# A change to a kernel

A Trainium2 kernel in raw Bass. Each change is traced through the code before it is run; then its result is given, and at the end why.

## The inputs

From the reference program:

~~~python
D_MODEL = 1024
BATCH = 1
SEQ = 512
DEPTH = 2
HEAD_DIM = 64
BLOCK = 128
EPS = 1e-6
NEG = -1e30
A_HEADS = 4
A_QK_DIM = 2 * HEAD_DIM
A_V_DIM = 2 * HEAD_DIM
B_HEADS = 8
B_KV_HEADS = 2
B_HALF_WINDOW = 128
C_PATTERNS = ((128, 1), (512, 4), (2048, 16))
C_HEADS_PER_GROUP = 4
C_HEADS = C_HEADS_PER_GROUP * len(C_PATTERNS)
D_HEADS = 12
D_Q_LORA = 384
D_KV_LORA = 256
D_NOPE = 64
D_ROPE = 32
D_V = 64
ROPE_THETA = 10000.0
NUM_BUCKETS = 32
MAX_DISTANCE = 1024
N_BIAS_HEADS = A_HEADS + B_HEADS
D_FF = -(-8 * D_MODEL // (3 * 256)) * 256
AB_IN = A_HEADS * (2 * A_QK_DIM + A_V_DIM) + (B_HEADS + 2 * B_KV_HEADS) * HEAD_DIM
AB_OUT = A_HEADS * A_V_DIM + B_HEADS * HEAD_DIM
CD_IN = 3 * C_HEADS * HEAD_DIM + D_Q_LORA + D_KV_LORA + D_ROPE
CD_OUT = C_HEADS_PER_GROUP * HEAD_DIM + D_HEADS * D_V
kernel_name = 'hybrid_diff_swa_dilated_mla_encoder'
_drawn_inputs = setup_inputs
def setup_inputs(seed: int = 0) -> dict:
    key = jax.random.key(seed)
    ks = jax.random.split(key, 24)
    f = jnp.float32
    ne = (DEPTH + 1) // 2
    no = DEPTH // 2
    def w(k, shape, fan_in):
        return jax.random.normal(k, shape, f) * fan_in ** -0.5
    def gain(k, shape):
        return 1.0 + 0.05 * jax.random.normal(k, shape, f)
    return {
        'x': jax.random.normal(ks[0], (BATCH, SEQ, D_MODEL), f),
        'bias_table': 0.3 * jax.random.normal(ks[1], (NUM_BUCKETS, N_BIAS_HEADS), f),
        'attn_norm': gain(ks[2], (DEPTH, D_MODEL)),
        'ffn_norm': gain(ks[3], (DEPTH, D_MODEL)),
        'final_norm': gain(ks[4], (D_MODEL,)),
        'ab_w_in': w(ks[5], (ne, D_MODEL, AB_IN), D_MODEL),
        'ab_lambda_q1': 0.1 * jax.random.normal(ks[6], (ne, HEAD_DIM), f),
        'ab_lambda_k1': 0.1 * jax.random.normal(ks[7], (ne, HEAD_DIM), f),
        'ab_lambda_q2': 0.1 * jax.random.normal(ks[8], (ne, HEAD_DIM), f),
        'ab_lambda_k2': 0.1 * jax.random.normal(ks[9], (ne, HEAD_DIM), f),
        'ab_subln': gain(ks[10], (ne, A_V_DIM)),
        'ab_sink': 0.5 * jax.random.normal(ks[11], (ne, B_HEADS), f),
        'ab_w_o': w(ks[12], (ne, AB_OUT, D_MODEL), AB_OUT),
        'cd_w_in': w(ks[13], (no, D_MODEL, CD_IN), D_MODEL),
        'cd_q_norm': gain(ks[14], (no, D_Q_LORA)),
        'cd_w_q_b': w(ks[15], (no, D_Q_LORA, D_HEADS * (D_NOPE + D_ROPE)), D_Q_LORA),
        'cd_kv_norm': gain(ks[16], (no, D_KV_LORA)),
        'cd_w_kv_b': w(ks[17], (no, D_KV_LORA, D_HEADS * (D_NOPE + D_V)), D_KV_LORA),
        'cd_w_o': w(ks[18], (no, CD_OUT, D_MODEL), CD_OUT),
        'ffn_w_gate': w(ks[19], (DEPTH, D_MODEL, D_FF), D_MODEL),
        'ffn_w_up': w(ks[20], (DEPTH, D_MODEL, D_FF), D_MODEL),
        'ffn_w_down': w(ks[21], (DEPTH, D_FF, D_MODEL), D_FF),
    }
def setup_inputs(seed=0):
    import zlib
    import numpy as np
    out = dict(_drawn_inputs(seed))
    spreads = {}
    factors = {'ab_lambda_q1': 3.417,
     'ab_lambda_k2': 8.0,
     'ab_sink': 8.0,
     'cd_q_norm': 8.0,
     'cd_kv_norm': 6.124}
    for name, (base, spread) in spreads.items():
        noise = np.random.default_rng([zlib.crc32(name.encode()), seed]).standard_normal(out[name].shape)
        drawn = base * np.exp(spread * noise) if base else spread * noise
        out[name] = __import__('jax').numpy.asarray(drawn.astype(out[name].dtype))
    for name, factor in factors.items():
        out[name] = (out[name] * factor).astype(out[name].dtype)
    return out
~~~

## The kernel

This version passes the check below. Parts that the changes do not touch are left out, as marked.

~~~python
import math
from contextlib import ExitStack
import numpy as np
import concourse.bass as bass
from concourse import mybir
F32 = mybir.dt.float32
F32R = mybir.dt.float32r
ALU = mybir.AluOpType
ACT = mybir.ActivationFunctionType
AX = mybir.AxisListType
P = 128
T = 512
DM = 1024
KC = DM // P
TB = T // P
D_FF = 2816
FC = D_FF // P
DOWN_HALF = FC // 2
HD = 64
# ... lines 20 to 25 left out
A_HEADS, B_HEADS = 4, 8
D_HEADS, D_NOPE, D_ROPE = 12, 64, 32
QC, KVC = 3, 2
D_TILES = QC + KVC
# ... lines 30 to 38 left out
U_LAT = U_C + N_C
N_LAT = QC + KVC + 2
U_D = U_LAT + N_LAT
# ... lines 42 to 45 left out
VECS = ((1024, 1, 1 << 20, 0, 4), (512, 1, 128, 4, 8), (384, 1, 64, 0, 4), (256, 4, 64, 4, 4), (256, 4, 127, 8, 4))
# ... lines 47 to 53 left out
def build_program(nc, io):
    with ExitStack() as ctx:
# ... lines 56 to 71 left out
        pn = sb("pn", [P, 2, T])
        tq = sb("tq", [P, 2, T + P])
        bias = sb("bias", [P, 2, 1024])
        og = sb("og", [P, 3, T])
# ... lines 76 to 86 left out
        neg_max = sb("neg_max", [P, 32])
# ... lines 88 to 111 left out
        s_bank = [pb("s0"), pb("s1")]
        t_bank = [pb("t0"), pb("t1")]
# ... lines 114 to 143 left out
        s_ready = sem("s_ready")
        scored = sem("scored")
        shift_ready = sem("shift_ready")
        exp_done = sem("exp_done")
        recip_done = sem("recip_done")
        part_done = sem("part_done")
        p_ready = sem("p_ready")
        t_ready = sem("t_ready")
        pt_hi = sem("pt_hi")
        t_free = sem("t_free")
# ... lines 154 to 191 left out
        def load_unit(sp, u, slot, name=None, first=None, j=None):
            if name is None:
                src, first = unit_source(u)
                at = src[u - first]
                static = True
            else:
                src = io[name]
                at = src[bass.ds(j, 1)].rearrange("a p n -> (a p) n")
                static = False
# ... lines 201 to 203 left out
        def prep_hi(act, u, slot, tiles, half=None):
# ... lines 205 to 209 left out
            act.activation(w_hi[:, slot, 0:n], raw[:, slot, 0:n], ACT.Copy).then_inc(w_hi_done, 1)
        def prep_lo(pool, u, slot, tiles):
            pool.wait_ge(w_hi_done, u + 1)
            n = tiles * P
            pool.tensor_tensor(w_lo[:, slot, 0:n], raw[:, slot, 0:n], w_hi[:, slot, 0:n].bitcast(F32),
                               ALU.subtract).then_inc(w_lo_done, 1)
# ... lines 216 to 241 left out
        def act_chunk(act, k, m, par, gain, with_xg=True, first_two=False):
# ... lines 243 to 245 left out
            if with_xg:
                g = gains[:, gain + m:gain + m + 1] if isinstance(m, int) else gains[:, bass.ds(m + gain, 1)]
                x_m, hi_m = chunk(xT, m), xg_chunk(0, m)
                act.activation(hi_m, x_m, ACT.Copy, scale=g).then_inc(xg_hi_done, 1)
# ... lines 250 to 254 left out
        def chunk(t, m):
            return t[:, m, :] if isinstance(m, int) else t[:, bass.ds(m, 1), :].rearrange("p a t -> p (a t)")
        def xg_chunk(part, m):
            return xg[:, part, m, :] if isinstance(m, int) else xg[:, part, bass.ds(m, 1), :].rearrange("p a t -> p (a t)")
        def dve_chunk_lo(dve, k, m, gain):
            dve.wait_ge(xg_hi_done, 8 * k + m + 1)
            g = gains[:, gain + m:gain + m + 1] if isinstance(m, int) else gains[:, bass.ds(m + gain, 1)]
            dve.scalar_tensor_tensor(xg_chunk(1, m), chunk(xT, m), g, xg_chunk(0, m).bitcast(F32),
                                     ALU.mult, ALU.subtract).then_inc(xg_lo_done, 1)
# ... lines 264 to 280 left out
            return (u // 3) % 2 if u < A_UNITS else (0 if u < U_QB else (u - U_QB) % 2)
        def b_keys(b):
            return max(0, b - 1), min(TB, b + 2)
# ... lines 284 to 290 stand in the diff
        def a_set(h, b):
            return 5 * h + b + 1
        def b_set(n):
            return A_SETS + n + 1
        def sync_program(sp):
# ... lines 296 to 304 left out
            def store_rows(v):
                length, _, _, first, heads = VECS[v]
                src = bass.AP(vec_dram.tensor, first * VEC_LEN + VEC_AT[v], [[VEC_LEN, heads], [0, P], [1, length]])
                dst = bass.AP(rep_dram.tensor, REP_AT[v], [[P * length, heads], [length, P], [1, length]])
                sp.dma_start(dst, src).then_inc(rows_stored[v], 16)
            def load_bias(v, head, slot, width, dst=None):
                length, _, _, first, _ = VECS[v]
                src = bass.AP(rep_dram.tensor, REP_AT[v] + (head - first) * P * length + P - 1,
# ... lines 313 to 323 left out
            for h in range(A_HEADS):
# ... lines 325 to 328 left out
                sp.wait_ge(scored, 8 * (h + 1))
# ... lines 330 to 334 left out
            for e in range(B_HEADS):
                for u in {0: (U_QB + 2, U_QB + 3), 2: (U_WO0,), 4: (U_WO0 + 1,)}.get(e, ()):
                    load_unit(sp, u, u % 2)
                if e + 2 < B_HEADS:
                    sp.wait_ge(scored, 8 * A_HEADS + 4 * (e + 1))
# ... lines 340 to 379 left out
        def pool_qk_lo(pool, i, u, dst):
            pool.wait_ge(qk_hi, i + 1)
            pool.tensor_tensor(dst[1], tq[:, u % 2, 0:T], dst[0].bitcast(F32), ALU.subtract).then_inc(qk_lo, 1)
# ... lines 383 to 385 left out
        def pool_evac_ab(pool, u):
            prep_lo(pool, u + 2, u % 2, KC)
            if kind_ab(u) != "v":
                pool_qk_lo(pool, qk_index(u), u, qk_dst(u))
        def pool_oc_lo(pool, c, src, before=0):
            pool.wait_ge(oc_hi, before + c + 1)
            pool.tensor_tensor(oc[:, 1, c, :], src, oc[:, 0, c, :].bitcast(F32), ALU.subtract).then_inc(oc_lo, 1)
        def pool_ab(pool):
# ... lines 394 to 397 left out
            for h in range(A_HEADS):
                for b in range(TB):
# ... lines 400 to 403 left out
                    if h >= 1 and b == 3:
                        pool_oc_lo(pool, h - 1, og[:, 1, :])
            for n in range(B_STEPS):
# ... lines 407 to 409 left out
                    pool_root(pool, A_HEADS)
                if n == 3:
# ... lines 412 to 419 stand in the diff
            pool_acc_start(pool, k)
            with pool.Fori(0, KC // 2) as i:
                for s in range(2):
                    prep_lo(pool, i * 2 + (u0 + s + 2), (u0 + s) % 2, KC)
# ... lines 424 to 427 left out
        def pool_ffn(pool, layer):
# ... lines 429 to 431 left out
            def hidden_lo(f, par):
                pool.wait_ge(h_hi, f + f0 + 1)
                pool.tensor_tensor(hid_chunk(1, f), pn[:, par, :], hid_chunk(0, f).bitcast(F32),
                                   ALU.subtract).then_inc(h_lo, 1)
            with pool.Fori(0, FC // 2 - 1) as i:
                for par in range(2):
                    f = i * 2 + par
                    prep_lo(pool, f * 2 + (u0 + 2), u0 % 2, KC)
                    prep_lo(pool, f * 2 + (u0 + 3), (u0 + 1) % 2, KC)
                    hidden_lo(f, par)
            for par in range(2):
                f = FC - 2 + par
                tiles = KC if par == 0 else DOWN_HALF
                prep_lo(pool, u0 + 2 * f + 2, u0 % 2, tiles)
                prep_lo(pool, u0 + 2 * f + 3, (u0 + 1) % 2, tiles)
# ... lines 447 to 464 left out
        def scalar_program(act):
# ... lines 466 to 468 left out
            act.dma_start(og[0:NB + 1, 0, :], io["one_hot"][:, VEC_AT[3]:VEC_LEN]).then_inc(consts_loaded, 16)
            act.dma_start(gains[:, :], io["gains"]).then_inc(consts_loaded, 16)
            act.dma_start(sink[:, :], bass.AP(io["sink"].tensor, 0, [[0, P], [1, B_HEADS]])).then_inc(consts_loaded, 16)
            act.dma_start(og[:, 1, 0:4 * HD], bass.AP(io["lambdas"].tensor, 0, [[0, P], [1, 4 * HD]])).then_inc(consts_loaded, 16)
# ... lines 473 to 484 left out
        def act_evac_ab(act, u):
            prep_hi(act, u + 2, u % 2, KC)
            if kind_ab(u) != "v":
                act.wait_ge(proj_t, u + 1)
                act.activation(qk_dst(u)[0], tq[:, u % 2, 0:T], ACT.Copy).then_inc(qk_hi, 1)
# ... lines 490 to 492 left out
        def act_set(act, n, dst, src):
            act.wait_ge(t_ready, n + 1)
            act.activation(dst, src, ACT.Copy).then_inc(pt_hi, 1)
        def bank3(bank, blocks, width=P):
            return bank[:, 0:blocks * width].rearrange("p (a t) -> p a t", a=blocks)
        def act_ab(act):
# ... lines 499 to 501 left out
            for h in range(A_HEADS):
                for b in range(TB):
                    n = 4 * h + b
                    for s in (2 * n, 2 * n + 1):
                        act.wait_ge(scored, s + 1)
# ... lines 507 to 509 left out
                    if b == 0:
                        act_set(act, a_set(h, -1), v_ab[:, h % 2, 0, :, :], bank3(t_bank[a_set(h, -1) % 2], TB))
# ... lines 512 to 515 left out
                    act_set(act, a_set(h, b), pt_ab[:, h % 2, 0, :, b * P:(b + 1) * P], bank3(t_bank[a_set(h, b) % 2], TB))
                    if h >= 1 and b == 3:
                        act_oc_a(act, h - 1)
            for n in range(B_STEPS):
# ... lines 520 to 527 stand in the diff
                        act.wait_ge(pv_done, A_HEADS - 1 + m // 4)
                    act_set(act, b_set(m), pt_ab[:, (m // 4) % 2, 0, ks:ke, b * P:(b + 1) * P],
                            bank3(t_bank[b_set(m) % 2], ke - ks))
                if n < B_TILES:
# ... lines 532 to 537 left out
                    act.activation(sc[:, s % 4, 0:w], sc[:, s % 4, 0:w], ACT.Exp, scale=-1.0,
                                   bias=neg_max[:, s % 8:s % 8 + 1], accum_out=row_sum[:, s % 8:s % 8 + 1])
                    act.activation(sink_exp[:, s % 8:s % 8 + 1], neg_max[:, s % 8:s % 8 + 1], ACT.Exp,
# ... lines 541 to 548 stand in the diff
                    act_evac_ab(act, U_QB + 1 + n // 8)
        def act_o_norm(act, h):
            act.wait_ge(pv_done, h + 1)
            if h >= 1:
                act.wait_ge(oc_lo, h)
            act.activation(og[:, 1, :], o_bank[:, :], ACT.Square)
            act.activation(og[:, 0, :], o_bank[:, :], ACT.Copy).then_inc(o_copied, 1)
        def act_oc_a(act, h):
            act.wait_ge(bc_used, 2 + h)
            act.activation(oc[:, 0, h, :], og[:, 1, :], ACT.Copy).then_inc(oc_hi, 1)
        def act_o_b(act, e):
            act.wait_ge(pv_done, A_HEADS + e + 1)
            if e % 2 == 0:
                act.wait_ge(oc_lo, A_HEADS + e // 2)
            half = e % 2
            act.activation(og[half * HD:(half + 1) * HD, 0, :], o_bank[0:HD, :], ACT.Copy).then_inc(o_copied, 1)
            if half:
                act.wait_ge(o_copied, A_HEADS + e + 1)
                act.activation(oc[:, 0, A_HEADS + e // 2, :], og[:, 0, :], ACT.Copy).then_inc(oc_hi, 1)
        def act_wo(act, layer):
# ... lines 569 to 572 left out
            def panel(m, s):
                prep_hi(act, m + (u0 + 2), (u0 + s) % 2, KC, half_of(m, u0 + 2, s))
                act_chunk(act, k, m, s, gain, first_two=isinstance(m, int) and m < 2)
# ... lines 576 to 583 left out
        def act_ffn(act, layer):
# ... lines 585 to 588 left out
            def hidden(f, par, u, tiles, half=None):
# ... lines 590 to 596 left out
                act.activation(hid_chunk(0, f), pn[:, par, :], ACT.Copy).then_inc(h_hi, 1)
# ... lines 598 to 603 left out
            for par in range(2):
                f = FC - 2 + par
                tiles = KC if par == 0 else DOWN_HALF
# ... lines 607 to 618 left out
            for m in (KC - 2, KC - 1):
                tiles = DOWN_HALF if m == KC - 2 else (KC if layer == 0 else 0)
                down(m, m % 2, u1 + 2 * m + 2, tiles)
        def vector_program(dve):
# ... lines 623 to 632 left out
            dve.scalar_tensor_tensor(lam[:, 4:5], lam[:, 3:4], LAMBDA_INIT, lam[:, 2:3], ALU.subtract, ALU.subtract).then_inc(lam_step, 1)
# ... lines 634 to 661 left out
        def dve_set(dve, n, dst_lo, src, dst_hi):
            dve.wait_ge(pt_hi, n + 1)
            dve.tensor_tensor(dst_lo, src, dst_hi.bitcast(F32), ALU.subtract).then_inc(t_free, 1)
        def score(dve, s, width, bank, bias_ap):
            dve.wait_ge(s_ready, s + 1)
            dve.tensor_tensor_reduce(out=sc[:, s % 4, 0:width], in0=bank[:, 0:width], in1=bias_ap, scale=-1.0, scalar=BIG,
                                     op0=ALU.add, op1=ALU.min, accum_out=neg_max[:, s % 8:s % 8 + 1]).then_inc(scored, 1)
        def dve_ab(dve):
            for u in range(3):
                dve_evac_ab(dve, u)
            for h in range(A_HEADS):
                dve.wait_ge(bias_loaded[h % 2], 16 * (h // 2 + 1))
                for b in range(TB):
                    n = 4 * h + b
                    for s in (2 * n, 2 * n + 1):
                        score(dve, s, T, s_bank[s % 2], bias[:, h % 2, 384 - b * P:384 - b * P + T])
# ... lines 678 to 687 left out
                    if b == 0:
                        k = a_set(h, -1)
                        dve_set(dve, k, v_ab[:, h % 2, 1, :, :], bank3(t_bank[k % 2], TB), v_ab[:, h % 2, 0, :, :])
# ... lines 691 to 694 left out
                    if h >= 1 and b == 2:
                        dve_diag(dve, h, og[:, 2, :])
# ... lines 697 to 700 left out
                    dve_set(dve, k, pt_ab[:, h % 2, 1, :, cols], bank3(t_bank[k % 2], TB), pt_ab[:, h % 2, 0, :, cols])
            for n in range(B_STEPS):
                if n == 0:
# ... lines 704 to 711 stand in the diff
                    ks, ke = b_keys(b)
                    w = (ke - ks) * P
                    head = e // 2 + 4 * (e % 2)
                    c = s % 8
                    if b == 0:
                        dve.wait_ge(bias_loaded[e % 2], 16 * ((A_HEADS + e) // 2 + 1))
                    j0 = (ks - b + 1) * P
                    score(dve, s, w, s_bank[s % 2], bias[:, e % 2, j0:j0 + w])
# ... lines 720 to 733 stand in the diff
                    cols = slice(b * P, (b + 1) * P)
                    dve_set(dve, k, pt_ab[:, (m // 4) % 2, 1, ks:ke, cols], bank3(t_bank[k % 2], ke - ks),
                            pt_ab[:, (m // 4) % 2, 0, ks:ke, cols])
                if n in (12, 20):
                    dve_evac_ab(dve, U_QB + 1 + n // 8)
        def dve_norm_b(dve, n):
            s = 8 * A_HEADS + n
            ks, ke = b_keys(n % 4)
            w = (ke - ks) * P
            c = s % 8
            dve.wait_ge(exp_done, s + 1)
            dve.tensor_tensor(row_sum[:, c:c + 1], row_sum[:, c:c + 1], sink_exp[:, c:c + 1], ALU.add).then_inc(part_done, 1)
# ... lines 746 to 751 stand in the diff
            dve.scalar_tensor_tensor(og[:, 1, :], og[:, 0, :], sub_gain[:, 0:1], m_bank[:, :], ALU.mult,
                                     ALU.mult).then_inc(bc_used, 1)
        def dve_panel(dve, k, m, u_last, bank, gain, with_xg=True):
# ... lines 755 to 772 left out
        def dve_ffn(dve, layer):
# ... lines 774 to 778 left out
            def hidden(f, par, u, first=False):
# ... lines 780 to 814 left out
        def unit_step(pe, u, kc, tiles, bank, rhs, slot, free=None, chunks=None):
# ... lines 816 to 830 left out
        def pe_set(pe, n, src, blocks, identity=None):
            if n >= 2:
                pe.wait_ge(t_free, n - 1)
# ... lines 834 to 836 left out
            mm.then_inc(t_ready, 1)
        def pe_ab(pe):
# ... lines 839 to 847 left out
            for h in range(A_HEADS):
                pe.wait_ge(qk_lo, 2 * h + 2)
                for b in range(TB):
                    n = 4 * h + b
                    for m in range(2):
                        s = 2 * n + m
                        if s >= 2:
                            pe.wait_ge(scored, s - 1)
# ... lines 856 to 858 left out
                        three(pe, s_bank[s % 2][:, :], q[:, 0, cols], q[:, 1, cols], k[:, 0, :], k[:, 1, :],
                              True, True).then_inc(s_ready, 1)
# ... lines 861 to 875 left out
            for n in range(B_STEPS):
                if n == 0:
                    pe.wait_ge(proj_t, U_VB + 1)
                    pe_set(pe, b_set(-1), lambda c: tq[:, U_VB % 2, c * P:(c + 1) * P], TB)
# ... lines 880 to 882 left out
                if n < B_TILES:
# ... lines 884 to 889 left out
                    pe.wait_ge(scored, s - 1)
                    rows, cols, keys = slice(hd * HD, (hd + 1) * HD), slice(b * P, (b + 1) * P), slice(ks * P, ke * P)
                    q, k = q_ab[rows, j % 2], k_ab[rows, 0]
                    three(pe, s_bank[s % 2][:, 0:(ke - ks) * P], q[:, 0, cols], q[:, 1, cols], k[:, 0, keys], k[:, 1, keys],
                          True, True).then_inc(s_ready, 1)
# ... lines 895 to 898 left out
                    wo_tile(pe, 0, m, m, kc)
                if n == 1:
                    pe.wait_ge(o_copied, A_HEADS)
# ... lines 902 to 911 stand in the diff
        AHEAD = [(m, kc) for kcs in (range(KC - 2), (KC - 2,)) for m in range(2) for kc in kcs]
        def wo_ahead_b(n):
            first = B_TILES - 8
            if n < first or n > B_TILES + 2:
                return []
            if n < B_TILES:
                return AHEAD[n - first:n - first + 1]
            return AHEAD[8 + 2 * (n - B_TILES):8 + 2 * (n - B_TILES) + 2]
        def wo_tile(pe, layer, m, s, kc):
            u0 = (U_WO0, U_WO1)[layer]
            k = (1, 3)[layer]
            ahead = isinstance(m, int)
# ... lines 924 to 929 left out
        def pe_pv_a(pe, h):
            pe.wait_ge(t_free, a_set(h, 3) + 1)
# ... lines 932 to 937 left out
        def pe_pv_b(pe, e):
            pe.wait_ge(t_free, b_set(4 * e + 3) + 1)
            pe.wait_ge(o_copied, A_HEADS + e)
            cols = slice((e % 2) * HD, (e % 2 + 1) * HD)
            for kc in (0, 3, 1, 2):
                qs, qe = b_keys(kc)
                mm = three(pe, o_bank[0:HD, qs * P:qe * P], v_ab[:, 0, 0, kc, cols], v_ab[:, 0, 1, kc, cols],
                           pt_ab[:, e % 2, 0, kc, qs * P:qe * P], pt_ab[:, e % 2, 1, kc, qs * P:qe * P], kc == 0, kc == 2)
            mm.then_inc(pv_done, 1)
# ... lines 947 to 996 left out
        C_TILE_LIST = [(c, ti) for c in range(6) for ti in range(c_tiles(c))]
        S_C = 8 * A_HEADS + B_TILES
        S_D = S_C + len(C_TILE_LIST)
# ... lines 1000 to 1008 left out
        SET_D = at
# ... lines 1010 to 1044 left out
        v_d = region(R0 + 4096, 2, 2, TB, HD)
# ... lines 1046 to 1052 left out
        def sp_bias_c(sp, load_bias, e):
# ... lines 1054 to 1056 left out
            if e >= 2:
                sp.wait_ge(scored, S_C + c_last_tile(e - 2) + 1)
            else:
                sp.wait_ge(scored, S_C)
# ... lines 1061 to 1066 left out
        def sp_layer1(sp, load_bias):
# ... lines 1068 to 1077 left out
            sp.wait_ge(scored, S_D)
# ... lines 1079 to 1090 left out
        def pe_layer1(pe):
# ... lines 1092 to 1100 left out
            for t in range(len(C_TILE_LIST)):
# ... lines 1102 to 1106 left out
                pe.wait_ge(scored, s - 1)
# ... lines 1108 to 1116 left out
                mm.then_inc(s_ready, 1)
# ... lines 1118 to 1153 left out
            for kc in range(D_TILES):
                d_step(pe, 0, kc)
            pe.wait_ge(proj_t, PROJ_D + 2)
            pe_set(pe, SET_D, lambda x: tq[:, 1, x * P:(x + 1) * P], TB)
            pe_head_d(pe, 0, 0)
            pe_head_d(pe, 1, 1)
            with pe.Fori(1, D_HEADS // 2 - 2) as i:
                for par in range(2):
                    pe_head_d(pe, i * 2 + par, par)
# ... lines 1163 to 1168 stand in the diff
            for m, kc in AHEAD[9:]:
                wo_tile(pe, 1, m, m, kc)
            pe_pv_d(pe, last, 1)
# ... lines 1172 to 1177 left out
        def pe_pv_c(pe, t):
            c, g, hd, blocks = c_tile(t)
            pe.wait_ge(t_free, c_sets["t", t] + 1)
            pe.wait_ge(o_copied, PV_C + t)
            cols = slice(hd * HD, (hd + 1) * HD)
            v, pt = v_c[:, c % 2], pt_c[t % 2]
            for i, b in enumerate(blocks):
                out = o_bank[0:HD, b * P:(b + 1) * P]
# ... lines 1186 to 1190 left out
        def pe_comb(pe, p, step):
# ... lines 1192 to 1204 left out
            if step < 3:
                for hd in range(2):
                    pe.wait_ge(comb_diag, 6 * p + 2 * step + hd + 1)
                    mm = pe.matmul(m_bank[hd * HD:(hd + 1) * HD, :], ones[:, 0:HD], sc[:, 2 + hd, :], start=True, stop=True)
                mm.then_inc(comb_bc, 1)
        def d_step(pe, h, kc):
            u = h + U_D
            slot = (U_D + (h if isinstance(h, int) else 0)) % 2
            return d_step_at(pe, h, kc, slot)
        def d_step_at(pe, h, kc, slot):
            u = h + U_D
# ... lines 1216 to 1221 left out
            mm = three(pe, g_bank[0 if q else 1][:, :], w_h, w_l, lat[:, 0, kc, :], lat[:, 1, kc, :],
                       kc in (0, QC), kc in (QC - 1, D_TILES - 1))
            if kc == QC - 1:
                mm.then_inc(q_done, 1)
# ... lines 1226 to 1236 stand in the diff
            pe.wait_ge(t_free, n - 1)
            for c in range(blocks):
                mm = pe.transpose(bank[:, c * P:(c + 1) * P], src(c), ident[:, :])
            mm.then_inc(t_ready, 1)
        def d_tile_set(pe, h, par, b):
            pe.wait_ge(p_ready, h * 4 + (AB_TILES + b + 1))
            pe_set_at(pe, set_d(h, b), t_bank[set_d_par(par, b, is_last(h))], lambda x: pn[:, b % 2, x * P:(x + 1) * P], TB)
        def pe_pv_d(pe, h, par):
            pe.wait_ge(t_free, set_d(h, 3) + 1)
            pe.wait_ge(o_copied, h + PV_D)
            for kc in range(TB):
                mm = three(pe, o_bank[0:HD, :], v_d[:, par, 0, kc, :], v_d[:, par, 1, kc, :],
                           pt_d[:, par, 0, kc, :], pt_d[:, par, 1, kc, :], kc == 0, kc == TB - 1)
            mm.then_inc(pv_done, 1)
        def pe_head_d(pe, h, par):
            first, last = isinstance(h, int) and h == 0, is_last(h)
            nslot = (U_D + par + 1) % 2
            pe.wait_ge(qk_lo, h * 2 + (QK_D + 2))
            for b in range(TB):
                s = h * 4 + (S_D + b)
                bank = s_bank[(S_D + b) % 2]
                pe.wait_ge(exp_done, s - 1)
                cols = slice(b * P, (b + 1) * P)
                three(pe, bank[:, :], q_d[:, par, 0, cols], q_d[:, par, 1, cols], k_d[:, par, 0, :], k_d[:, par, 1, :],
                      True, True).then_inc(s_ready, 1)
                if not last:
# ... lines 1263 to 1279 stand in the diff
                j = u - U_C
                act.wait_ge(proj_t, T_AB + j + 1)
                act.activation(qk_dst_c(u)[0], tq_c[j % 2], ACT.Copy).then_inc(qk_hi, 1)
        def qk_dst_c(u):
# ... lines 1284 to 1286 left out
            return k_c[:, slot, 0, HD:HD + T], k_c[:, slot, 1, HD:HD + T]
        def act_layer1(act):
            for j in range(3):
                act_evac_c(act, U_C + j)
            for t in range(len(C_TILE_LIST)):
                c, g, hd, blocks = c_tile(t)
                act.wait_ge(scored, S_C + t + 1)
# ... lines 1294 to 1303 left out
                if C_TILE_LIST[t][1] == 0:
                    act_set(act, c_sets["v", c, 0], v_c[:, c % 2, 0, 0:TB, :], bank3(t_bank[c_sets["v", c, 0] % 2], TB))
                    if g == 0:
                        act_set(act, c_sets["v", c, 1], v_c[:, c % 2, 0, TB, :], t_bank[c_sets["v", c, 1] % 2][:, 0:P])
# ... lines 1308 to 1314 left out
            for c in range(N_LAT):
                u = U_LAT + c
                prep_hi(act, u + 2, u % 2, tiles_of(u + 2))
                if c < QC + KVC:
# ... lines 1319 to 1326 left out
                    act.activation(lat[:, 0, c, :], tq_c[(u - U_C) % 2], ACT.Copy).then_inc(qk_hi, 1)
# ... lines 1328 to 1332 left out
            for slot in range(2):
                ins = act.activation(k_d[:, slot, 0, :], og[:, 1, :], ACT.Copy)
# ... lines 1335 to 1337 left out
            prep_hi(act, U_D + 2, (U_D + 2) % 2, D_TILES)
            act_set(act, SET_D, v_d[:, 0, 0, :, :], bank3(t_bank[SET_D % 2], TB)[:, :, HD:P])
            act_head_d(act, 0, 0)
            act_head_d(act, 1, 1)
            with act.Fori(1, D_HEADS // 2 - 2) as i:
                for par in range(2):
                    act_head_d(act, i * 2 + par, par, i)
# ... lines 1345 to 1350 stand in the diff
            act_wo(act, 1)
            act_ffn(act, 1)
        def lat_sq_dst(c):
            return (sc[:, 1, :], sc[:, 0, :], sc[:, 0, :], og[:, 2, :], og[:, 1, :])[c]
# ... lines 1355 to 1357 left out
        def act_oc_c(act, p):
            act.wait_ge(mix_done, 3 * (p + 1))
            act.activation(oc[:, 0, p, :], mix[:, :], ACT.Copy).then_inc(oc_hi, 1)
        def act_o_c(act, t):
# ... lines 1362 to 1366 left out
            rows = slice(hd * HD, (hd + 1) * HD)
            if g == 0:
                cols = slice(blocks[0] * P, blocks[0] * P + 2 * P)
                act.activation(og[rows, 0, cols], o_bank[0:HD, cols], ACT.Copy).then_inc(o_copied, 1)
            else:
                act.activation(og[rows, g, :].rearrange("p (l s) -> p s l", s=4),
                               o_bank[0:HD, :].rearrange("p (s l) -> p s l", s=4), ACT.Copy).then_inc(o_copied, 1)
        def act_q_d(act, h, par):
            act.wait_ge(proj_t, h * 2 + (PROJ_D + 1))
            act.activation(q_d[:, par, 0, :], tq[:, 0, 0:T], ACT.Copy).then_inc(qk_hi, 1)
        def act_kv_d(act, h, par):
            act.wait_ge(proj_t, h * 2 + (PROJ_D + 2))
            act.activation(k_d[0:HD, par, 0, :], tq[0:HD, 1, 0:T], ACT.Copy).then_inc(qk_hi, 1)
        def act_pt_d(act, h, par, b):
            n = set_d(h, b)
            bank = t_bank[set_d_par(par, b, is_last(h))]
            act.wait_ge(t_ready, n + 1)
            act.activation(pt_d[:, par, 0, :, b * P:(b + 1) * P], bank3(bank, TB), ACT.Copy).then_inc(pt_hi, 1)
        def act_o_d(act, h, par, i=None):
            act.wait_ge(pv_done, h + (PV_D + 1))
            if par == 0:
                act.wait_ge(oc_lo, (10 + h // 2) if isinstance(h, int) else i + 10)
            act.activation(og[par * HD:(par + 1) * HD, 0, :], o_bank[0:HD, :], ACT.Copy).then_inc(o_copied, 1)
            if par:
                act.wait_ge(o_copied, h + (PV_D + 1))
                if isinstance(i, int):
                    dst = oc[:, 0, 2 + i, :]
                else:
# ... lines 1395 to 1430 stand in the diff
                i = qk_index_c(u)
                pool.wait_ge(qk_hi, i + 1)
                hi, lo = qk_dst_c(u)
                pool.tensor_tensor(lo, tq_c[(u - U_C) % 2], hi.bitcast(F32), ALU.subtract).then_inc(qk_lo, 1)
        def pool_layer1(pool):
# ... lines 1436 to 1443 left out
            for c in range(N_LAT):
                u = U_LAT + c
                prep_lo(pool, u + 2, u % 2, tiles_of(u + 2))
# ... lines 1447 to 1451 left out
                if c == 4:
                    pool.wait_ge(lat_sq, 5)
                    pool.wait_ge(lat_acc, 1)
                    pool.tensor_tensor(sc[:, 0, :], og[:, 2, :], og[:, 1, :], ALU.add).then_inc(lat_acc, 1)
                if c < QC + KVC:
                    pool.wait_ge(qk_hi, QK_LAT + c + 1)
                    pool.tensor_tensor(lat[:, 1, c, :], tq_c[(u - U_C) % 2], lat[:, 0, c, :].bitcast(F32),
                                       ALU.subtract).then_inc(qk_lo, 1)
# ... lines 1460 to 1464 left out
            for slot in range(2):
                ins = pool.tensor_tensor(k_d[:, slot, 1, :], og[:, 1, :], k_d[:, slot, 0, :].bitcast(F32), ALU.subtract)
            ins.then_inc(qk_lo, 1)
            pool_root(pool, 8)
            pool_qk_d(pool, 0, 0)
            prep_lo(pool, U_D + 2, (U_D + 2) % 2, D_TILES)
            pool_head_d(pool, 0, 0)
            pool_head_d(pool, 1, 1)
            with pool.Fori(1, D_HEADS // 2 - 2) as i:
                for par in range(2):
                    pool_head_d(pool, i * 2 + par, par, i)
            for h in range(D_HEADS - 4, D_HEADS):
                pool_head_d(pool, h, h % 2)
            pool_oc_lo(pool, D_HEADS // 2 + 1, og[:, 0, :], 8)
# ... lines 1479 to 1481 left out
        def pool_oc_lo_c(pool, p):
            pool_oc_lo(pool, p, mix[:, :], 8)
        def pool_qk_d(pool, h, par):
            pool.wait_ge(qk_hi, h * 2 + (QK_D + 1))
            pool.tensor_tensor(q_d[:, par, 1, :], tq[:, 0, 0:T], q_d[:, par, 0, :].bitcast(F32), ALU.subtract).then_inc(qk_lo, 1)
            pool.wait_ge(qk_hi, h * 2 + (QK_D + 2))
            pool.tensor_tensor(k_d[0:HD, par, 1, :], tq[0:HD, 1, 0:T], k_d[0:HD, par, 0, :].bitcast(F32),
# ... lines 1489 to 1499 stand in the diff
                    pool.wait_ge(oc_hi, i + (8 + 2))
                    dst = oc[:, 1, bass.ds(i + 1, 1), :].rearrange("p a t -> p (a t)")
# ... lines 1502 to 1507 stand in the diff
            if j >= 2 and kind_c(u - 2) != "v":
                dve.wait_ge(qk_lo, qk_index_c(u - 2) + 1)
            scale = HD ** -0.5 if kind_c(u) == "q" else 1.0
            dve.scalar_tensor_tensor(tq_c[j % 2], g_bank[j % 2][:, :], scale, rstd[:, :], ALU.mult, ALU.mult).then_inc(proj_t, 1)
        def dve_comb(dve, p, step):
            if step == 0:
# ... lines 1514 to 1521 left out
                for g in (1, 2):
                    out = nat[:, :].rearrange("p (s g h b) -> p g b s h", s=2, g=3, h=2)[:, g]
                    dve.tensor_reduce(out, picked[:, (g - 1) * HD:g * HD].rearrange("p (c s h b) -> p c s h b", c=TB, s=2, h=2),
                                      AX.X, ALU.add)
                dve.tensor_copy(nat_v[:, :, 0, :], stats[:, :].rearrange("p (r s g x) -> p r s g x", r=2, s=2, g=3)[:, p, :, 0, :]).then_inc(comb_step, 1)
                dve.wait_ge(comb_step, 7 * p + 2)
                dve.tensor_reduce(least[:, 0:8], nat_v[:, 0].rearrange("p g x -> p x g"), AX.X, ALU.min).then_inc(comb_step, 1)
                dve.wait_ge(comb_step, 7 * p + 3)
                w3 = comb_w[:, 0:24].rearrange("p (g x) -> p g x", g=3)
                dve.tensor_tensor(w3, least[:, 0:8].unsqueeze(1).broadcast_to([P, 3, 8]), nat_v[:, 0], ALU.subtract).then_inc(comb_diff, 1)
# ... lines 1532 to 1534 left out
                dve.tensor_reduce(least[:, 8:16], nat_v[:, 0].rearrange("p g x -> p x g"), AX.X, ALU.add).then_inc(comb_step, 1)
# ... lines 1536 to 1549 left out
            if step == 0:
                if p == 1:
                    dve.wait_ge(oc_lo, 9)
                dve.tensor_tensor(mix[:, :], og[:, 0, :], m_bank[:, :], ALU.mult).then_inc(mix_done, 1)
            else:
                dve.tensor_tensor(og[:, step, :], og[:, step, :], m_bank[:, :], ALU.mult).then_inc(mix_part, 1)
                dve.wait_ge(mix_part, 2 * p + step)
                dve.wait_ge(mix_done, 3 * p + step)
                dve.tensor_tensor(mix[:, :], mix[:, :], og[:, step, :], ALU.add).then_inc(mix_done, 1)
        def dve_bias_c(dve, e):
            g, slot = (e // 2) % 3, e % 2
            dve.wait_ge(bias_loaded[slot], 16 * c_bias_count(e))
            if g == 0:
                dve.memset(bias[:, slot, 0:HD], NEG)
                dve.memset(bias[:, slot, 1024 - HD:1024], NEG).then_inc(edges_closed, 1)
                dve.wait_ge(edges_closed, {0: 1, 1: 2, 6: 3, 7: 4}[e])
        def dve_layer1(dve):
# ... lines 1567 to 1577 left out
            for t in range(len(C_TILE_LIST)):
# ... lines 1579 to 1582 left out
                dve.wait_ge(s_ready, S_C + t + 1)
# ... lines 1584 to 1589 left out
                ins.then_inc(scored, 1)
# ... lines 1591 to 1630 left out
            dve.tensor_tensor(og[:, 1, :], tq_c[0], tq_c[1], ALU.add).then_inc(kpe_ready, 1)
# ... lines 1632 to 1638 left out
            dve.wait_ge(pt_hi, SET_D + 1)
            dve.tensor_tensor(v_d[:, 0, 1, :, :], bank3(t_bank[SET_D % 2], TB)[:, :, HD:P], v_d[:, 0, 0, :, :].bitcast(F32),
                              ALU.subtract).then_inc(t_free, 1)
            dve_head_d(dve, 0, 0)
            dve_head_d(dve, 1, 1)
            with dve.Fori(1, D_HEADS // 2 - 2) as i:
                for par in range(2):
                    dve_head_d(dve, i * 2 + par, par)
            for h in range(D_HEADS - 4, D_HEADS):
# ... lines 1648 to 1653 stand in the diff
            dve_ffn(dve, 1)
            n = NORM_AT[4]
            dve_mean(dve, n, DM)
# ... lines 1657 to 1671 left out
        def dve_kv_d(dve, h):
            dve.wait_ge(unit_done, h + (U_D + 1))
            dve.wait_ge(qk_lo, h * 2 + QK_D)
            dve.tensor_tensor(tq[:, 1, 0:T], g_bank[1][:, :], rstd[:, :], ALU.mult).then_inc(proj_t, 1)
        def dve_pt_d(dve, h, par, b):
            n = set_d(h, b)
            bank = t_bank[set_d_par(par, b, is_last(h))]
            cols = slice(b * P, (b + 1) * P)
            dve.wait_ge(pt_hi, n + 1)
            dve.tensor_tensor(pt_d[:, par, 1, :, cols], bank3(bank, TB), pt_d[:, par, 0, :, cols].bitcast(F32),
                              ALU.subtract).then_inc(t_free, 1)
        def dve_norm_d(dve, h, par, b):
            s = h * 4 + (S_D + b)
            n = h * 4 + (AB_TILES + b)
            c = (S_D + 4 * par + b) % 8
# ... lines 1687 to 1717 stand in the diff
        @block.gpsimd
        def _(pool):
            gpsimd_program(pool)
# ... lines 1721 to 1828 left out
~~~

## The check

Each version is built for the chip and then run in the instruction-level simulator with its race detector on. The run must end, and the outputs must be finite and agree with the reference within bounds. A version can fail by a data race, a semaphore race, a deadlock, NaN or inf, wrong values, a read of memory that it has not written, or a refusal by the build. The simulator fills memory that was never written with NaN and refuses most reads of bytes that still belong to an earlier tile. The race detector takes semaphore waits and drains, with what follows from them, as order. Queue order serves between TensorE's matmuls and transposes, except in the row-tile case below; on another engine it does not order a compute instruction's write after an earlier compute instruction's read, whatever the distance. It also counts as data races, when nothing orders them, two engines on one PSUM bank and 32-partition quadrant, reads included; two matmuls from different row tiles of one tiling mode into one bank and quadrant; and two Pool instructions in which different Q7 cores both read or both write the same 16 partitions, the cores being counted from each operand's start partition. A wait on an engine's compute instruction covers its earlier compute instructions. Most reads of SBUF or PSUM bytes last written under another tensor's name are refused, padding included.

## Change 1, to the kernel above

~~~diff
--- before.py
+++ after.py
@@ -284,7 +284,7 @@
         AB_TILES = 4 * A_HEADS + 4 * B_HEADS
         A_SETS = 5 * A_HEADS
         B_TILES = 4 * B_HEADS
-        B_STEPS = B_TILES + 4
+        B_STEPS = B_TILES + 5
         N_PROJ = N_AB + N_C + N_LAT + 2 * D_HEADS
         QK_ALL = QK_AB + 12 + QC + KVC + 1 + 2 * D_HEADS
         ALL_TILES = AB_TILES + TB * D_HEADS
@@ -412,8 +412,8 @@
                     pool_oc_lo(pool, A_HEADS - 1, og[:, 1, :])
                 if n in (12, 20):
                     pool_evac_ab(pool, U_QB + 1 + n // 8)
-                if n >= 11 and n % 8 == 3:
-                    pool_oc_lo(pool, A_HEADS + (n - 11) // 8, og[:, 0, :])
+                if n >= 12 and n % 8 == 4:
+                    pool_oc_lo(pool, A_HEADS + (n - 12) // 8, og[:, 0, :])
         def pool_wo(pool, layer):
             k = (1, 3)[layer]
             u0 = (U_WO0, U_WO1)[layer]
@@ -520,8 +520,8 @@
                 if n == 0:
                     act_set(act, b_set(-1), v_ab[:, 0, 0, :, :], bank3(t_bank[b_set(-1) % 2], TB))
                     act_evac_ab(act, U_QB + 1)
-                if 2 <= n < B_TILES + 2:
-                    m = n - 2
+                if 3 <= n < B_TILES + 3:
+                    m = n - 3
                     b = m % 4
                     ks, ke = b_keys(b)
                     if b == 0:
@@ -541,8 +541,8 @@
                                    bias=sink[:, head:head + 1]).then_inc(exp_done, 1)
                 if n == 0:
                     act_o_norm(act, A_HEADS - 1)
-                if n >= 7 and n % 4 == 3:
-                    act_o_b(act, (n - 7) // 4)
+                if n >= 8 and n % 4 == 0:
+                    act_o_b(act, (n - 8) // 4)
                 if n == 3:
                     act_oc_a(act, A_HEADS - 1)
                 if n in (12, 20):
@@ -704,8 +704,6 @@
                     k = b_set(-1)
                     dve_set(dve, k, v_ab[:, 0, 1, :, :], bank3(t_bank[k % 2], TB), v_ab[:, 0, 0, :, :])
                     dve_evac_ab(dve, U_QB + 1)
-                if 1 <= n <= B_TILES:
-                    dve_norm_b(dve, n - 1)
                 if n < B_TILES:
                     e, b = n // 4, n % 4
                     s = 8 * A_HEADS + n
@@ -720,14 +718,16 @@
                     dve.wait_ge(scored, s + 1)
                     dve.tensor_scalar(neg_max[:, c:c + 1], neg_max[:, c:c + 1], neg_sink[:, head:head + 1], None,
                                       ALU.min).then_inc(shift_ready, 1)
+                if 1 <= n <= B_TILES:
+                    dve_norm_b(dve, n - 1)
                 if n == 1:
                     dve_mean(dve, A_HEADS, P)
                 if n == 2:
                     dve_diag(dve, A_HEADS, og[:, 2, :])
                 if n == 3:
                     dve_o_norm(dve, A_HEADS - 1)
-                if 2 <= n < B_TILES + 2:
-                    m = n - 2
+                if 3 <= n < B_TILES + 3:
+                    m = n - 3
                     b = m % 4
                     ks, ke = b_keys(b)
                     k = b_set(m)
@@ -746,6 +746,8 @@
             dve.wait_ge(part_done, 4 * A_HEADS + n + 1)
             dve.reciprocal(inv_sum[:, c:c + 1], row_sum[:, c:c + 1]).then_inc(recip_done, 1)
             dve.wait_ge(recip_done, 4 * A_HEADS + n + 1)
+            if n >= 2:
+                dve.wait_ge(t_ready, b_set(n - 2) + 1)
             dve.tensor_scalar(pn[:, n % 2, 0:w], sc[:, s % 4, 0:w], inv_sum[:, c:c + 1], None, ALU.mult).then_inc(p_ready, 1)
         def dve_o_norm(dve, h):
             dve.wait_ge(bc_ready, 2 + h)
@@ -902,10 +904,10 @@
                     pe_stat(pe, A_HEADS, og[:, 1, :])
                 if n == 2:
                     pe_broadcast(pe, A_HEADS, og[:, 2, :])
-                if n >= 6 and n % 4 == 2:
-                    pe_pv_b(pe, (n - 6) // 4)
-                if 1 <= n <= B_TILES:
-                    m = n - 1
+                if n >= 7 and n % 4 == 3:
+                    pe_pv_b(pe, (n - 7) // 4)
+                if 2 <= n < B_TILES + 2:
+                    m = n - 2
                     ks, ke = b_keys(m % 4)
                     pe.wait_ge(p_ready, 4 * A_HEADS + m + 1)
                     pe_set(pe, b_set(m), lambda c: pn[:, m % 2, c * P:(c + 1) * P], ke - ks)
@@ -1163,6 +1165,7 @@
             for h in range(D_HEADS - 4, D_HEADS):
                 pe_head_d(pe, h, h % 2)
             last = D_HEADS - 1
+            d_tile_set(pe, last, 1, 2)
             for m, kc in AHEAD[7:9]:
                 wo_tile(pe, 1, m, m, kc)
             d_tile_set(pe, last, 1, 3)
@@ -1226,11 +1229,11 @@
             if kc == D_TILES - 1:
                 mm.then_inc(unit_done, 1)
         def set_d(h, b):
-            if isinstance(h, int) and h == D_HEADS - 1 and b >= 2:
+            if is_last(h):
                 return SET_D + 5 * h + b + 1
-            return h * 5 + (SET_D + {0: 1, 1: 2, -1: 3, 2: 4, 3: 5}[b])
+            return h * 5 + (SET_D + {0: 1, -1: 2, 1: 3, 2: 4, 3: 5}[b])
         def set_d_par(h_par, b, last=False):
-            return (SET_D + h_par + ({0: 1, 1: 2, -1: 3, 2: 4, 3: 5}[b] - (1 if last and b >= 2 else 0))) % 2
+            return (SET_D + h_par + (b + 1 if last else {0: 1, -1: 2, 1: 3, 2: 4, 3: 5}[b])) % 2
         def is_last(h):
             return isinstance(h, int) and h == D_HEADS - 1
         def pe_set_at(pe, n, bank, src, blocks):
@@ -1263,17 +1266,17 @@
                     for kc in (range(QC), range(QC, D_TILES), (), ())[b]:
                         d_step_at(pe, h + 1, kc, nslot)
                 else:
-                    for m, kc in (AHEAD[0:3], AHEAD[3:5], (), AHEAD[5:7])[b]:
+                    for m, kc in (AHEAD[0:3], AHEAD[3:5], AHEAD[5:6], AHEAD[6:7])[b]:
                         wo_tile(pe, 1, m, m, kc)
-                if b == 0 and not first:
-                    d_tile_set(pe, h - 1, 1 - par, 3)
-                if b == 2 and not first:
-                    pe_pv_d(pe, h - 1, 1 - par)
+                if b < 2 and not first:
+                    d_tile_set(pe, h - 1, 1 - par, b + 2)
                 if b == 3 and not last:
                     pe.wait_ge(proj_t, h * 2 + (PROJ_D + 4))
                     pe_set_at(pe, set_d(h, -1), t_bank[set_d_par(par, -1)], lambda x: tq[:, 1, x * P:(x + 1) * P], TB)
-                if b >= 1:
-                    d_tile_set(pe, h, par, b - 1)
+                if b >= 2:
+                    d_tile_set(pe, h, par, b - 2)
+                if b == 3 and not first:
+                    pe_pv_d(pe, h - 1, 1 - par)
         def act_evac_c(act, u):
             prep_hi(act, u + 2, u % 2, tiles_of(u + 2))
             if kind_c(u) != "v":
@@ -1345,6 +1348,8 @@
             for h in range(D_HEADS - 4, D_HEADS):
                 act_head_d(act, h, h % 2)
             last = D_HEADS - 1
+            act_pt_d(act, last, 1, 1)
+            act_o_d(act, last - 1, 0, D_HEADS // 2 - 1)
             act_pt_d(act, last, 1, 2)
             act_pt_d(act, last, 1, 3)
             act_o_d(act, last, 1, D_HEADS // 2 - 1)
@@ -1395,36 +1400,36 @@
                     act.nop(nofuse=True)
                     dst = oc[:, 0, bass.ds(i + 2, 1), :].rearrange("p a t -> p (a t)")
                 act.activation(dst, og[:, 0, :], ACT.Copy).then_inc(oc_hi, 1)
+        def act_v_d(act, h, par):
+            act.wait_ge(t_ready, set_d(h - 1, -1) + 1)
+            act.activation(v_d[:, par, 0, :, :], bank3(t_bank[set_d_par(1 - par, -1)], TB)[:, :, HD:P],
+                           ACT.Copy).then_inc(pt_hi, 1)
         def act_head_d(act, h, par, i=None):
-            first, last = isinstance(h, int) and h == 0, is_last(h)
+            static = isinstance(h, int)
+            first, last = static and h == 0, is_last(h)
             for b in range(TB):
                 s = h * 4 + (S_D + b)
                 c = (S_D + 4 * par + b) % 8
-                if b < 2 and not first:
-                    act_pt_d(act, h - 1, 1 - par, 2 + b)
-                if b >= 2:
-                    if b == 2 and not (isinstance(h, int) and h < 2):
+                if b == 0 and not first:
+                    if not (static and h < 2):
                         act.wait_ge(pv_done, h + (PV_D - 1))
-                    act_pt_d(act, h, par, b - 2)
+                    act_v_d(act, h, par)
+                if b < 3 and not first:
+                    act_pt_d(act, h - 1, 1 - par, b + 1)
+                if b == 3:
+                    act_pt_d(act, h, par, 0)
                 act.wait_ge(scored, s + 1)
                 act.activation(sc[:, b, :], s_bank[(S_D + b) % 2][:, :], ACT.Exp, bias=neg_max[:, c:c + 1],
                                accum_out=row_sum[:, c:c + 1]).then_inc(exp_done, 1)
+                if b == 0 and not (static and h < 2):
+                    act_o_d(act, h - 2, par, h // 2 - 1 if static else i - 1)
                 if b == 1 and not last:
                     act_q_d(act, h + 1, 1 - par)
                 if b == 2 and not last:
                     act_kv_d(act, h + 1, 1 - par)
                     u = h + (U_D + 3)
-                    static = isinstance(h, int)
                     tiles = KC if static and h + 3 >= D_HEADS else D_TILES
                     prep_hi(act, u, (U_D + par + 3) % 2, tiles, None if static else i + (U_D + par + 3) // 2)
-                if b == 3 and not first:
-                    j = (h - 1) // 2 if isinstance(h, int) else (i - 1 if par == 0 else i)
-                    act_o_d(act, h - 1, 1 - par, j)
-                if b == 3 and not last:
-                    n = set_d(h, -1)
-                    act.wait_ge(t_ready, n + 1)
-                    act.activation(v_d[:, 1 - par, 0, :, :], bank3(t_bank[set_d_par(par, -1)], TB)[:, :, HD:P],
-                                   ACT.Copy).then_inc(pt_hi, 1)
         def pool_evac_c(pool, u):
             prep_lo(pool, u + 2, u % 2, tiles_of(u + 2))
             if kind_c(u) != "v":
@@ -1489,11 +1494,7 @@
                                ALU.subtract).then_inc(qk_lo, 1)
         def pool_head_d(pool, h, par, i=None):
             static = isinstance(h, int)
-            if not is_last(h):
-                pool_qk_d(pool, h + 1, 1 - par)
-                tiles = KC if static and h + 3 >= D_HEADS else D_TILES
-                prep_lo(pool, h + (U_D + 3), (U_D + par + 3) % 2, tiles)
-            if par == 0 and not (static and h == 0):
+            if par == 1 and not (static and h < 2):
                 if static:
                     pool_oc_lo(pool, 1 + h // 2, og[:, 0, :], 8)
                 else:
@@ -1502,6 +1503,10 @@
                     src = oc[:, 0, bass.ds(i + 1, 1), :].rearrange("p a t -> p (a t)")
                     pool.nop(nofuse=True)
                     pool.tensor_tensor(dst, og[:, 0, :], src.bitcast(F32), ALU.subtract).then_inc(oc_lo, 1)
+            if not is_last(h):
+                pool_qk_d(pool, h + 1, 1 - par)
+                tiles = KC if static and h + 3 >= D_HEADS else D_TILES
+                prep_lo(pool, h + (U_D + 3), (U_D + par + 3) % 2, tiles)
         def dve_evac_c(dve, u):
             j = u - U_C
             dve.wait_ge(unit_done, u + 1)
@@ -1648,6 +1653,7 @@
                 dve_head_d(dve, h, h % 2)
             last = D_HEADS - 1
             dve_norm_d(dve, last, 1, 3)
+            dve_pt_d(dve, last, 1, 1)
             dve_pt_d(dve, last, 1, 2)
             dve_pt_d(dve, last, 1, 3)
             dve_wo(dve, 1)
@@ -1687,31 +1693,34 @@
             dve.wait_ge(exp_done, s + 1)
             dve.reciprocal(inv_sum[:, c:c + 1], row_sum[:, c:c + 1]).then_inc(recip_done, 1)
             dve.wait_ge(recip_done, n + 1)
+            if b >= 2:
+                dve.wait_ge(t_ready, set_d(h, b - 2) + 1)
+            elif not (isinstance(h, int) and h == 0):
+                dve.wait_ge(t_ready, set_d(h - 1, b + 2) + 1)
             dve.tensor_scalar(pn[:, b % 2, :], sc[:, b, :], inv_sum[:, c:c + 1], None, ALU.mult).then_inc(p_ready, 1)
         def dve_head_d(dve, h, par):
             first, last = isinstance(h, int) and h == 0, is_last(h)
             for b in range(TB):
                 s = h * 4 + (S_D + b)
                 c = (S_D + 4 * par + b) % 8
+                dve.wait_ge(s_ready, s + 1)
+                dve.tensor_reduce(neg_max[:, c:c + 1], s_bank[(S_D + b) % 2][:, :], AX.X, ALU.max, negate=True).then_inc(scored, 1)
                 if b >= 1:
                     dve_norm_d(dve, h, par, b - 1)
                 elif not first:
                     dve_norm_d(dve, h - 1, 1 - par, 3)
-                dve.wait_ge(s_ready, s + 1)
-                dve.tensor_reduce(neg_max[:, c:c + 1], s_bank[(S_D + b) % 2][:, :], AX.X, ALU.max, negate=True).then_inc(scored, 1)
-                if b < 2 and not first:
-                    dve_pt_d(dve, h - 1, 1 - par, 2 + b)
-                if b >= 2:
-                    dve_pt_d(dve, h, par, b - 2)
+                if b == 0 and not first:
+                    dve.wait_ge(pt_hi, set_d(h - 1, -1) + 1)
+                    dve.tensor_tensor(v_d[:, par, 1, :, :], bank3(t_bank[set_d_par(1 - par, -1)], TB)[:, :, HD:P],
+                                      v_d[:, par, 0, :, :].bitcast(F32), ALU.subtract).then_inc(t_free, 1)
+                if b < 3 and not first:
+                    dve_pt_d(dve, h - 1, 1 - par, b + 1)
+                if b == 3:
+                    dve_pt_d(dve, h, par, 0)
                 if b == 1 and not last:
                     dve_q_d(dve, h + 1)
                 if b == 2 and not last:
                     dve_kv_d(dve, h + 1)
-                if b == 3 and not last:
-                    k = set_d(h, -1)
-                    dve.wait_ge(pt_hi, k + 1)
-                    dve.tensor_tensor(v_d[:, 1 - par, 1, :, :], bank3(t_bank[set_d_par(par, -1)], TB)[:, :, HD:P],
-                                      v_d[:, 1 - par, 0, :, :].bitcast(F32), ALU.subtract).then_inc(t_free, 1)
         @block.sync
         def _(sp):
             sync_program(sp)
~~~

### Trace

1. Hunks in order.
- `B_STEPS` 36 → 37.
- Pool B: `pool_oc_lo` moves from n=11,19,.. to n=12,20,.., after `pool_evac_ab`.
- ACT B: set copies use m=n-3 instead of n-2. `act_o_b` moves to n=8,12,...
- DVE B: `dve_norm_b(n-1)` now follows `score` of n; sets use m=n-3; a `t_ready` wait guards `pn[:, n % 2]`.
- PE B: `pe_pv_b` at n=7,11,..; sets use m=n-2.
- PE D tail: extra `d_tile_set(last, 1, 2)`. `set_d` and `set_d_par` are renumbered to 0,-1,1,2,3.
- `pe_head_d`: tile sets lag two, PV moves to b=3, AHEAD is re-split.
- ACT D: `act_v_d`, `act_pt_d` and `act_o_d` move, with tail calls.
- Pool D: `oc_lo` moves to par 1, before `pool_qk_d`.
- DVE D: reduce before norm, v_d and pt_d moved, `t_ready` wait before `pn`.

2. B loop ends. PE sets m=0..31 run at n=2..33. ACT and DVE sets m=31 run at n=34 (`n < B_TILES + 3`). `pe_pv_b` has e=0 at 7 and e=7 at 35. `act_o_b` has e=7 at n=36. Pool at n=36 gives chunk 4+3=7. All fit in 37 steps.

3. Can B deadlock? At step n PE scores (needs `scored` of n-2), then sets n-2. That set needs `p_ready` of n-2, from DVE step n-1, and `t_free` of set n-4, from DVE step n-1. DVE step n-1 needs s_ready n-1, exp n-2 (ACT step n-2), `t_ready` of set n-4 (norm n-2 waits for `b_set(n-4)+1`, PE step n-2) and `pt_hi` of set n-4 (ACT step n-1, before its exp). Everything is earlier. At n=7, PV 0 needs `t_free` of `b_set(3)`, DVE step 6. ACT step 8 needs PV 0 from PE step 7. No cycle.

4. `sc[:, s % 4]` on DVE: `score` s overwrites what norm s-4 read, and queue order does not count on DVE. `dve.wait_ge(s_ready, s + 1)` follows a PE matmul issued after PE step s-1, which waited `p_ready` for tile s-3. That covers norm s-4. At n=1..3 the earlier readers are A tiles, and DVE step 0 waited `pt_hi` of `b_set(-1)`, set 20, behind A set 19, whose source is the last A tile's `pn`. Ordered.

5. `pn` in B: norm n writes the slot that set n-2 read. `dve.wait_ge(t_ready, b_set(n - 2) + 1)` closes n>=2. For n=0,1 the wait on set 20's `pt_hi` covers the A sets. `neg_max`, `row_sum`, `inv_sum` turn over every 8 tiles. Score s finds exp s-2 already waited for on DVE, and exp s waits for a DVE instruction after norm s-8. Recip n follows the wait on an earlier set's `t_ready`, thus `p_ready` of n-8.

6. `pt_ab`: ACT at m=4e waits `pv_done` ≥ 3+e, meaning PV e-2 is finished. That PV runs at PE step 4e-1, ACT waits at step 4e+3. Reuse is safe and live.

7. Pool at n=12: evac first, then chunk 4. ACT at n=12 does `act_o_b(1)` then evac, neither waiting on Pool's chunk 4. `act_o_b(2)` at n=16 waits oc_lo 5, supplied by Pool n=12. AHEAD's kc=6 at n=34 wants chunk 6, Pool n=28. The waits inside `wo_tile` are left out.

8. D numbering. PE order in head h is (h-1,2), (h-1,3), (h,0), (h,-1), (h,1). Numbers 1,2,3 of head h followed by 4,5 agree with 0:1,-1:2,1:3,2:4,3:5. The last head issues 0,1 inside, 2,3 in the tail, numbered 1..4 by `b + 1`. `set_d` parity is SET_D+h+k, equal to `set_d_par`. ACT's order is b=0 v(h-1), pt 1; b=1 pt 2; b=2 pt 3; b=3 (h,0). DVE's is the same. So `pt_hi` and `t_free` counts match, tails included.

9. D liveness, middle head h=6.
- PE b=0: score waits exp (5,2). Set (5,2) needs t_free of v set (5,-1), DVE b=0, after its reduce of (6,0), already scored. ACT b=0 begins with `pv_done` of head 4, given by PE head 5 b=3.
- PE b=1: set (5,3) needs norm (5,3) and t_free of (5,1), both DVE b=0. Norm (5,3) waits t_ready of (5,1), PE head 5.
- PE b=2: set (6,0) needs norm (6,0), DVE b=1, whose wait is on (5,2), PE b=0; and t_free of (5,2), DVE b=1.
- PE b=3: v set needs t_free of (5,3), DVE b=2; set (6,1) needs t_free of (6,0), DVE b=3, after score (6,3), issued before on PE. PV 5 needs `o_copied` of head 4, ACT head 6 b=0.
No cycle.

10. First and last heads. Head 0 sets (0,0) after SET_D. Head 1 has PV 0 at b=3, and ACT head 2 b=0 waits for it. In the tail: set 11,2 is SET_D+58 and needs set (11,0) freed, DVE b=3. Set 11,3 needs (11,1) freed by the added `dve_pt_d(dve, last, 1, 1)`. PV 11 needs head 10 copied by the added `act_o_d(act, last - 1, ...)`, whose PV 10 ran in head 11 b=3.

11. Does the `oc_lo` wait starve? `act_o_d` for head 10 waits 15: C and earlier 10, pairs 0..4. Pool's par 1 calls at h=3,5,7,9,11 provide pairs 0..4. At h=11, ACT b=0 has given oc_hi of pair 4. In the loop, i=1: ACT passes `i - 1`, so the wait is 9+i=10 and destination chunk i+1; Pool uses `oc[..i + 1..]` and oc_hi i+10. They agree. Static h=9: j=3, chunk 5, and Pool 1+4=5. Agree. Pool's reordered `pool_qk_d` follows an ACT b=0 event, before `act_q_d` at b=1, so it delays nothing circularly.

12. WAR in D. `sc[:, b, :]`: exp (h,b) needs norm (h-1,b) finished. The scored wait for (h,3) covers norm (h,1); for (h,0) it covers norm (h-1,2). Enough. `pn`: norm (h,b) waits set (h,b-2) or (h-1,b+2), the slot's previous reader; for h=0 the SET_D `pt_hi` wait covers PE's earlier reads. `v_d` and `pt_d` of parity par: ACT's b=0 wait on PV h-2 precedes all writes; DVE follows through `pt_hi`. `tq[:, 1]`: set (h,-1) reads it in PE b=3, and `dve_kv_d(h+2)` waits a later PE `unit_done`. `og[:, 0]`: the even head's oc_lo wait covers Pool's read.

13. Banks. `s_bank` refills after exp s-2; ACT reads after `scored`. `t_bank` is ACT, then DVE by `pt_hi`, then PE by `t_free, n - 1`. `o_bank` refills after `o_copied`. AHEAD slices 0:3, 3:5, 5:6, 6:7, 7:9, 9: lose nothing; kc=6 uses pair 4, ready in head 11.

14. No operand is of a new kind. `static` is now defined before its uses. `act_v_d` writes head 1's v_d before PV 1 reads it in PE head 2.

15. Weighing: no printed line shows a fault. The riskiest new access is the `sc` overwrite and exp running ahead of the moved norms, closed in B by `s_ready` behind PE's `p_ready` wait and in D by `act.wait_ge(scored, s + 1)`. The `pn` rewrite is closed by the added `t_ready` waits. The forecast is a pass, with residual risk in omitted lines.

Verdict before the run: it passes the check (chance of passing: 85 in 100).

### Result

The version passed the check.

## Why change 1 passed

A near version failed with a data race:

~~~text
RaceCondition: Single-core race (core 0)
WRITE(pn) without proper synchronization with prior op READ(pn) which is PE instruction #967, but this WRITE is only synchronized with PE instructions through #951.
Prior Instruction I-5886 :  PE Matmult wait:S[t_free]>=49 out=[dt.float32@t0_set:[[512, 128], [1, 128]]] in=[dt.float32@ident_set:[[128, 128], [1, 128]], dt.float32@pn_set+512:[[1024, 128], [1, 128]]] start_tensor_calc=True stop_tensor_calc=True is_transpose=True tile_size=(128, 128) tile_position=(0, 0) 
[cut]
~~~

From that version to this one:

~~~diff
--- before.py
+++ after.py
@@ -747,4 +747,6 @@
             dve.reciprocal(inv_sum[:, c:c + 1], row_sum[:, c:c + 1]).then_inc(recip_done, 1)
             dve.wait_ge(recip_done, 4 * A_HEADS + n + 1)
+            if n >= 2:
+                dve.wait_ge(t_ready, b_set(n - 2) + 1)
             dve.tensor_scalar(pn[:, n % 2, 0:w], sc[:, s % 4, 0:w], inv_sum[:, c:c + 1], None, ALU.mult).then_inc(p_ready, 1)
         def dve_o_norm(dve, h):
@@ -1692,4 +1694,8 @@
             dve.reciprocal(inv_sum[:, c:c + 1], row_sum[:, c:c + 1]).then_inc(recip_done, 1)
             dve.wait_ge(recip_done, n + 1)
+            if b >= 2:
+                dve.wait_ge(t_ready, set_d(h, b - 2) + 1)
+            elif not (isinstance(h, int) and h == 0):
+                dve.wait_ge(t_ready, set_d(h - 1, b + 2) + 1)
             dve.tensor_scalar(pn[:, b % 2, :], sc[:, b, :], inv_sum[:, c:c + 1], None, ALU.mult).then_inc(p_ready, 1)
         def dve_head_d(dve, h, par):
~~~

The easiest break is the rewrite of `pn`. PE now transposes tile m one step later (`m = n - 2`), so a norm can reach a slot still being read. The added `dve.wait_ge(t_ready, b_set(n - 2) + 1)` stands before the write of `pn[:, n % 2, 0:w]`. The rule comes from the stated check: only waits and drains, with what follows from them, order a DVE write after a PE read.

In the near version both waits were missing. Its message names a transpose into `t0_set` reading `pn_set+512` with `wait:S[t_free]>=49`. `pe_set` waits `n - 1`, so this is set 50, that is `b_set(29)`, slot 1. The unordered write is likely norm 31, issued at DVE step 32. For norms 2 to 30, the wait of `score` n+1 on `s_ready` reaches a matmul issued after set n-2. At step 32 `if n < B_TILES` skips the score, and nothing printed covers set 29.

Layer D has the same end: norm (11,3) in the tail has no next tile's reduce, with its `s_ready` wait, in front of it, and set (11,1) comes after score (11,3) on PE. `dve.wait_ge(t_ready, set_d(h, b - 2) + 1)` closes it. That second race was not run separately.

On a chip. No chip run of this version is shown, and a pass in the simulator leaves that open.

The trace in hindsight. The forecast was right. Step 5 decided it for B and step 12 for D, both quoting or naming the added `t_ready` waits on the slot's previous reader. The recount agrees: 37 steps, `b_set(-1)` = 20, set 11,2 at SET_D+58, and `oc_lo` 15 for head 10. The trace did not single out the ends, norm 31 and norm (11,3), where the added waits are the only printed cover. Step 7 left the waits inside `wo_tile` open, and step 12 took PE's earlier reads of `pn` on lines left out; the pass settles both for the checker.

To carry over. When a consumer is delayed by a step in a software pipeline over a two-slot buffer, check the last trips, where the next score and its wait drop out, for a wait that reaches the slot's previous reader.
